# A change to a kernel

A Trainium2 kernel in raw Bass. Each change is traced through the code before it is run; then its result is given, and at the end why.

## The inputs

From the reference program:

~~~python
D_MODEL = 1024
BATCH = 1
SEQ = 512
DEPTH = 2
CHUNK = 64
Q_BLOCK = 128
EPS = 1e-6
NEG_INF = -1e30
MLA_HEADS = 8
QK_NOPE = 64
QK_ROPE = 32
V_HEAD = 64
Q_LORA = 256
KV_LORA = 128
ROPE_THETA = 10000.0
MLA_WIDTH = MLA_HEADS * V_HEAD
POOL_WINDOWS = (2, 4, 8, 16)
POOL_GROUPS = 4
POOL_GROUP_DIM = 64
POOL_WIDTH = POOL_GROUPS * POOL_GROUP_DIM
POOL_MAX_WIN = 16
SGU_BLOCK = 128
SGU_GROUPS = 4
SGU_GROUP_DIM = 64
SGU_WIDTH = SGU_GROUPS * SGU_GROUP_DIM
CONV_K = 3
CONV_WIDTH = 256
N_BRANCH = 4
D_FF = ((8 * D_MODEL + 3 * 256 - 1) // (3 * 256)) * 256
IN_SIZES = (Q_LORA, KV_LORA, QK_ROPE, POOL_WIDTH, SGU_WIDTH, SGU_WIDTH,
            CONV_WIDTH, CONV_WIDTH, CONV_WIDTH, N_BRANCH * D_MODEL)
IN_WIDTH = sum(IN_SIZES)
N_A = DEPTH // 2
N_B = DEPTH - N_A
LEFT_CHUNKS = 8
BAND = (LEFT_CHUNKS + 1) * CHUNK
PAD = LEFT_CHUNKS * CHUNK
D_RNN = D_MODEL
LRU_BLOCKS = 8
LRU_BW = D_RNN // LRU_BLOCKS
CONV_W = 4
LRU_C = 8.0
N_HEADS = 16
HEAD_DIM = D_MODEL // N_HEADS
def setup_inputs(seed=0):
    out = dict(first_inputs(seed))
    for name, value in second_inputs(seed + 1).items():
        if name != "x":
            out[name + "_2"] = value
    return out
def setup_inputs(seed=0):
    import zlib
    import numpy as np
    out = dict(_drawn_inputs(seed))
    spreads = {}
    factors = {'g_cq': 6.738,
     'g_ckv': 4.102,
     'a_norm_2': 4.298,
     'a_conv_b_2': 3.94,
     'a_b_gate_2': 8.0,
     'kv_norm_2': 8.0,
     'k_norm_2': 8.0,
     'b_norm_2': 8.0,
     'b_q_norm_2': 8.0,
     'b_rel_bias_2': 8.0}
    for name, (base, spread) in spreads.items():
        noise = np.random.default_rng([zlib.crc32(name.encode()), seed]).standard_normal(out[name].shape)
        drawn = base * np.exp(spread * noise) if base else spread * noise
        out[name] = __import__('jax').numpy.asarray(drawn.astype(out[name].dtype))
    for name, factor in factors.items():
        out[name] = (out[name] * factor).astype(out[name].dtype)
    return out
~~~

## The kernel

This version passes the check below. Parts that the changes do not touch are left out, as marked.

~~~python
import concourse.bass as bass
from concourse import mybir
from contextlib import ExitStack
F32 = mybir.dt.float32
F32R = mybir.dt.float32r
ALU = mybir.AluOpType
ACT = mybir.ActivationFunctionType
AX = mybir.AxisListType
P = 128
S = 512
D = 1024
DT = D // P
# ... lines 13 to 18 left out
UNIT = 8 * P
WSLOTS = 4
AHEAD = 2
L1 = 2
H1, NOPE, ROPE, VH = 8, 64, 32, 64
QK = NOPE + ROPE
FT = 22
CHUNKS = (8, 8, 6)
U_IN, U_SLOTS, U_YA, U_OUT = 18, 6 * H1 - 1, DT // 2, DT
U_FFN = 2 * FT + DT * len(CHUNKS)
U_LAYER = U_IN + U_SLOTS + U_YA + U_OUT + U_FFN
# ... lines 30 to 39 left out
B2 = L1 * U_LAYER
# ... lines 41 to 46 left out
VCOL, NV = {}, 0
# ... lines 48 to 50 left out
NORMS = {}
# ... lines 52 to 56 left out
    NORMS[_n] = (len(NORMS), _base, _pbase, _t, _pe)
# ... lines 58 to 61 left out
SPLIT, SRC, _at, _src = {}, {}, 0, 0
# ... lines 63 to 67 left out
    SPLIT[_n], SRC[_n] = _at, _src
    _at += _t
    _src += _t * _v
XDONE = {"post_mix0": 0, "post_ffn0": 8, "post_mix1": 16, "post_ffn1": 24, "a_out": 32, "mlp0": 40, "b_out": 48, "mlp1": 56}
def build(nc, xT, w_all, vecs, cossin, win_fix, pool_w, sgu_wT, sgu_b, sgu_g, bias2, outT):
# ... lines 73 to 81 left out
    KB = 1024
    X = at("X", [P, DT, S], F32, room(16 * KB))
    w_hi = at("w_hi", [P, WSLOTS, UNIT], F32R, room(WSLOTS * 4 * KB))
    ow = room(WSLOTS * 4 * KB)
    w_raw = at("w_raw", [P, WSLOTS, UNIT], F32, ow)
    w_lo = at("w_lo", [P, WSLOTS, UNIT], F32R, ow)
    oh = room(32 * KB)
    H_hi = at("H_hi", [P, DT, S], F32R, oh)
    H_lo = at("H_lo", [P, DT, S], F32R, oh + 16 * KB)
# ... lines 91 to 123 left out
    Dn = at("Dn", [P, DT, S], F32, o3)
# ... lines 125 to 134 left out
    ACC = at("ACC", [P, S], F32, og)
    SQ = at("SQ", [P, 2, S], F32, og + 2 * KB)
    G = at("G", [P, 3, S], F32, og)
    XS = at("XS", [P, 2, S], F32, room(4 * KB))
    V = at("V", [P, NV], F32, room(NV * 4))
    CS = at("CS", [P, S], F32, room(2 * KB))
    ident = at("ident", [P, P], F32, room(512))
    ones = at("ones", [P, P], F32, room(512))
# ... lines 143 to 148 left out
    st = at("st", [P, 2, 16], F32, room(128))
# ... lines 150 to 154 left out
    with ctx:
        ps = ctx.enter_context(nc.psum_tensor("ps", [P, 8, S], F32))
        def sem(n):
            return ctx.enter_context(nc.semaphore(n))
        w_loaded = [sem(f"w_loaded{i}") for i in range(WSLOTS)]
        w_hi_ready, w_lo_ready, w_used, unit_out = sem("w_hi_ready"), sem("w_lo_ready"), sem("w_used"), sem("unit_out")
        w_lo_half = sem("w_lo_half")
# ... lines 162 to 165 left out
        x_done = sem("x_done")
        sqp_ready, sq_summed = sem("sqp_ready"), sem("sq_summed")
        g_lin = sem("g_lin")
        gelu_in, cq_root = sem("gelu_in"), sem("cq_root")
        sq_ready, sq_added, ssum_ready, std_ready = sem("sq_ready"), sem("sq_added"), sem("ssum_ready"), sem("std_ready")
        src_ready = sem("src_ready")
        hi_ready = sem("hi_ready")
        lo_ready = sem("lo_ready")
# ... lines 174 to 176 left out
        br_mm, br_act, br_vec = sem("br_mm"), sem("br_act"), sem("br_vec")
        s_ready, max_ready, exp_done, s_free = sem("s_ready"), sem("max_ready"), sem("exp_done"), sem("s_free")
        p_ready, t_done, pt_a, pt_v, pv_done = sem("p_ready"), sem("t_done"), sem("pt_a"), sem("pt_v"), sem("pv_done")
        sig_done = sem("sig_done")
        merged, merged_hi, merged_lo = sem("merged"), sem("merged_hi"), sem("merged_lo")
        f_lin, f_act = sem("f_lin"), sem("f_act")
        lru_act, lru_vec = sem("lru_act"), sem("lru_vec")
        lru_mm, lru_sig, lru_tanh, lru_exp = sem("lru_mm"), sem("lru_sig"), sem("lru_tanh"), sem("lru_exp")
        rec_tap, lru_sq = sem("rec_tap"), sem("lru_sq")
# ... lines 186 to 191 stand in the diff
        bias_loaded = sem("bias_loaded")
        stored = sem("stored")
        def v(name, k=0, n=1):
            return V[:, VCOL[name] + k:VCOL[name] + k + n]
        def f(ap):
            return ap.bitcast(F32)
# ... lines 198 to 207 left out
            t = early[:, u, :] if u < 2 else early2 if u == 2 else probs2[:, u % 4, :]
            return t[:, c:c + n * w[s]]
        def kept_pair(u, s):
            return kept(u, s, 0, 2).rearrange("p (e c) -> p e c", e=2)
# ... lines 212 to 217 stand in the diff
            return ps[:, 4 + k, :] if k < 4 else rec[:, k, :]
        def spare(n):
            return ps[:, 4 + n % 4, :]
        def root_of(n):
            return spare(n) if n >= 4 else lru_t[:, n, :]
        def first_units(l):
            u = l * U_LAYER
            return dict(win=u, slots=u + U_IN, ya=u + U_IN + U_SLOTS, out=u + U_IN + U_SLOTS + U_YA,
                        ffn=u + U_IN + U_SLOTS + U_YA + U_OUT)
# ... lines 227 to 241 left out
        def part(l, h, n):
            return N_PART * l + 1 + S_PARTS[h] + n + 1
# ... lines 244 to 255 left out
        def _(eng):
# ... lines 257 to 273 left out
        def _(eng):
# ... lines 275 to 312 left out
        def _(act):
            def split_weights(u, c):
                if isinstance(u, int) and u >= NU:
                    return
                act.wait_ge(w_loaded[c % WSLOTS], (u - (c % WSLOTS)) * (16 // WSLOTS) + 16)
                nc.scalar.activation(w_hi[:, c % WSLOTS, :], w_raw[:, c % WSLOTS, :], ACT.Copy).then_inc(w_hi_ready, 1)
            def tick(u, c=None):
                split_weights(u + AHEAD, (u if c is None else c) + AHEAD)
            def norm_tile(name, src, ready, k, split, dst):
                n, b, pb, t, on_pe = NORMS[name]
                if ready is x_loaded:
                    act.wait_ge(x_loaded[k], 16)
                else:
# ... lines 326 to 333 stand in the diff
                    act.wait_ge(sq_added, b + k - 1)
                nc.scalar.activation(SQ[:, (b + k) % 2, :], src(k), ACT.Square).then_inc(sq_ready, 1)
                if split:
                    nc.scalar.activation(dst(k), src(k), ACT.Copy, scale=v(name, k)).then_inc(hi_ready, 1)
            def norm(name, src, ready, d, split=None, dst=None, meanwhile=None, by_token=False, after=None):
                n, b, pb, t, on_pe = NORMS[name]
                for k in range(t):
                    norm_tile(name, src, ready, k, split, dst)
                    if after:
                        after(k)
                norm_root(name, d, meanwhile, by_token)
            def norm_root(name, d, meanwhile=None, by_token=False):
                n, b, pb, t, on_pe = NORMS[name]
                if meanwhile:
                    meanwhile()
                act.wait_ge(ssum_ready, n + 1)
                if not on_pe:
                    act.wait_ge(sq_added, b + t)
                if by_token:
# ... lines 353 to 358 stand in the diff
                for k in range(DT):
                    tick(u0 + k)
                    if k:
                        tile(k - 1)
            H_dst = lambda k: H_hi[:, k, :]
            def split_src(name, t, dst, src):
                for k in range(t):
                    act.wait_ge(src_ready, SRC[name] + k + 1)
                    nc.scalar.activation(dst(k), src(k), ACT.Copy).then_inc(hi_ready, 1)
# ... lines 368 to 399 left out
            def gate(l, h, b):
                dst = G[:, b - 1, :] if b else G0[:, h, :]
                act.wait_ge(g_lin, l * 4 * DT + 4 * h + (b or 4))
                nc.scalar.activation(dst, dst, ACT.Sigmoid).then_inc(sig_done, 1)
            def slot(l, h):
# ... lines 405 to 414 left out
                for j in range(4):
                    w = P * (j + 1)
                    i = nc.scalar.activation(probs[:, off:off + w], score(j, 0, w), ACT.Exp, bias=st[:, g % 2, j:j + 1],
                                             scale=QK ** -0.5, accum_out=st[:, g % 2, 4 + j:5 + j])
# ... lines 419 to 439 left out
            def merge_hi(l, m):
                act.wait_ge(merged, l * DT + m + 1)
                nc.scalar.activation(M_hi[:, m, :], XS[:, m % 2, :], ACT.Copy).then_inc(merged_hi, 1)
            act.wait_ge(consts_loaded, 16)
            nc.scalar.activation(hn[:, 0, 0:1], v("eps"), ACT.Copy)
            for l in range(L1):
                U = first_units(l)
                w0 = U["win"]
                def layer_tables():
# ... lines 449 to 459 stand in the diff
                        act.wait_ge(x_loaded[k], 16)
                        nc.scalar.activation(H_hi[:, k, :], X[:, k, :], ACT.Copy, scale=v("pre_mix0", k)).then_inc(hi_ready, 1)
                    split_weights(1, 1)
                    norm("pre_mix0", lambda k: X[:, k, :], x_loaded, D, meanwhile=lambda: (tick(w0 + 1), tick(w0 + 2), layer_tables()),
                         after=lambda k: tick(U["win"]) if k == 3 else None)
                for u in range(w0 + 2 if l else w0 + 3, w0 + 4):
# ... lines 466 to 482 left out
                for t in range(2):
                    for q in range(2):
                        r = slice(64 * q, 64 * q + 64)
                        i = nc.scalar.activation(Y_hi[r, 4 + t, :], ps[r, POOL_BANK[2 * t + q], :], ACT.Copy,
                                                 scale=V[r, VCOL[f"pool_scale{l}"] + t:VCOL[f"pool_scale{l}"] + t + 1])
# ... lines 488 to 498 left out
                for m, u in enumerate((U["ya"], U["ya"] + 1, U["ya"] + 2, None, U["ya"] + 3, None, None, None)):
                    if u is not None:
                        tick(u)
                    merge_hi(l, m)
# ... lines 503 to 518 stand in the diff
                    for j in range(size):
                        e = off + j + l * FT
                        for q in range(2):
                            if 2 * j + q >= ticked:
                                tick(u0 + 2 * j + q if i is None else i * 24 + (u0 + 2 * j + q), u0 + 2 * j + q)
                        e = e if i is None else i * 8 + e
                        act.wait_ge(f_lin, e + 1)
                        nc.scalar.activation(fb[:, j % 2, :], fa[:, j % 2, :], ACT.Silu).then_inc(f_act, 1)
                        act.wait_ge(src_ready, e + (1 + SRC[f"ffn{l}"] - l * FT))
                        nc.scalar.activation(Y_hi[:, j, :], XS[:, j % 2, :], ACT.Copy).then_inc(hi_ready, 1)
                    for m in range(DT):
                        tick(u0 + 2 * size + m if i is None else i * 24 + (u0 + 2 * size + m), u0 + 2 * size + m)
                        if last and m:
                            post_square(f"post_ffn{l}", U["ffn"] + U_FFN - DT, m - 1)
                ffn(8, 0, U["ffn"], 0, 4)
                ffn(8, 0, U["ffn"], 1)
                if l == 0:
                    act.wait_ge(lru_vec, 1)
                    nc.scalar.activation(sp[:, 8:16], sp[:, 0:8], ACT.Exp).then_inc(lru_act, 1)
# ... lines 538 to 547 stand in the diff
            def gates(q):
                if q % 2:
                    act.wait_ge(w_used, U_GATE[q // 2] + 1)
                else:
                    act.wait_ge(lru_mm, q // 2 + 1)
# ... lines 553 to 718 left out
        def _(pe):
            MM = nc.tensor.matmul
            def three(out, wh, wl, xh, xl, start, stop):
                MM(out, wh, xh, start=start, stop=False)
                MM(out, wh, xl, start=False, stop=False)
                return MM(out, wl, xh, start=False, stop=stop)
            def unit(u, c, out, xh, xl, tiles, free, ready=None, squares=None, step=1, made=lo_ready):
                pe.wait_ge(w_lo_ready, u + 1)
                if free is not None:
                    pe.wait_ge(unit_out, free)
                s = c % WSLOTS
                for k in range(tiles):
                    if squares:
                        squares(k)
                    if ready is not None:
# ... lines 734 to 739 stand in the diff
                def product(u, k):
                    s = u % WSLOTS
                    return three(ps[:, s, :], w_hi[:, s, k * P:(k + 1) * P], w_lo[:, s, k * P:(k + 1) * P], xh(k), xl(k), k == 0, k == DT - 1)
                def tile(k):
                    pe.wait_ge(lo_ready, ready + k + 1)
                for k in range(wide):
                    tile(k)
                    for u in range(u0, u0 + n - (1 if k < late else 0)):
                        if late and k == late and u == u0 + n - 1:
                            pe.wait_ge(w_lo_ready, u0 + n)
                            pe.wait_ge(unit_out, u0 + n - 4)
                            for q in range(late):
                                product(u, q)
                        product(u, k)
                    if squares:
                        squares(k)
                for u in range(u0, u0 + n):
                    for k in range(wide, DT):
                        if u == u0:
                            tile(k)
                        m = product(u, k)
                        if u == u0 and squares:
                            squares(k)
                    m.then_inc(w_used, 1)
            Hh, Hl = (lambda k: H_hi[:, k, :]), (lambda k: H_lo[:, k, :])
            Yh, Yl = (lambda k: Y_hi[:, k, :]), (lambda k: Y_lo[:, k, :])
            Mh, Ml = (lambda k: M_hi[:, k, :]), (lambda k: M_lo[:, k, :])
# ... lines 767 to 807 stand in the diff
                    for i in range(j + 1):
                        c0 = col[i] + (j - i) * P
                        m = nc.tensor.transpose(ps[:, at[i], c0:c0 + P], probs_of(j)[:, i * P:(i + 1) * P], ident[:])
                m.then_inc(done, 1)
# ... lines 812 to 933 left out
            def attended(l):
                for q in range(U_YA):
                    u = first_units(l)["ya"] + q
                    pe.wait_ge(w_lo_ready, u + 1)
                    for e in range(2):
                        o = YA0 + 2 * q + e
                        freed(l, o)
                        for k in range(4):
                            if q == 0 and e == 0:
                                pe.wait_ge(lo_ready, SPLIT[f"att{l}"] + k + 1)
                            c0 = (4 * e + k) * P
                            m = three(ps[:, bank(o), :], w_hi[:, u % 4, c0:c0 + P], w_lo[:, u % 4, c0:c0 + P], Y_hi[:, k, :], Y_lo[:, k, :], k == 0, k == 3)
                        m.then_inc(w_used if e else part_mm, 1)
            pe.wait_ge(consts_made, 6)
            for _ in range(20):
                MM(ps[:, 5, 0:P], ones64[:], ident[:], start=True, stop=True)
            pe.wait_ge(consts_made, 12)
            for l in range(L1):
# ... lines 952 to 958 stand in the diff
                    gemm(w0 + 1, 2, Hh, Hl)
                    norm("pre_mix0")
                    gemm(w0 + 3, 2, Hh, Hl)
                norm(f"cq{l}")
                gemm(w0 + 5, 2, Hh, Hl)
                norm(f"ckv{l}")
                gemm(w0 + 7, 3, Hh, Hl)
                pe.wait_ge(unit_out, w0 + 8)
# ... lines 967 to 993 left out
                for i in range(4):
# ... lines 995 to 997 left out
                    MM(o, C_hi[:, 2, t], w_lo[:, u % 4, 0:S], start=False, stop=False)
                    m = MM(o, C_lo[:, 2, t], w_hi[:, u % 4, 0:S], start=False, stop=True)
                m.then_inc(w_used, 1)
                for h in range(H1):
                    slot(l, h)
# ... lines 1003 to 1024 stand in the diff
                if n < 4:
                    pe.wait_ge(unit_out, U_REC[4 + (n - B2) % 4] + 1)
                else:
                    pe.wait_ge(gelu_in, n - 3)
                unit(U_GELU[n], U_GELU[n], ps[:, n % 4, :], Hh, Hl, 8, None)
            def gates(q):
                u = U_GATE[q // 2]
                pe.wait_ge(w_lo_ready, u + 1)
# ... lines 1033 to 1087 left out
            def between(i, at=4):
                def one(k):
                    if k == at:
                        if i % 8 >= 2:
                            head_turn(i - 2)
                        if i % 8:
                            head_sums(i - 1)
                return one
            unit(UK, UK, ps[:, UK % 4, :], Hh, Hl, 8, UK - 3, SPLIT["kv_norm"])
            n, b, pb, t, on_pe = NORMS["kv_norm"]
# ... lines 1098 to 1106 left out
            for half in range(2):
                for q in range(4):
# ... lines 1109 to 1115 left out
                    for k in range(2):
# ... lines 1117 to 1123 left out
                        for i in range(4):
                            t = slice(i * P, (i + 1) * P)
                            first, last = q == 0 and k == 0, q == 3 and k == 1
# ... lines 1127 to 1152 left out
        def _(dve):
            VE = nc.vector
            links = [0]
            def link(ins):
                links[0] += 1
                ins.then_inc(chain, 1)
                dve.wait_ge(chain, links[0])
# ... lines 1160 to 1172 left out
            def add_squares(name, k):
                n, b, pb, t, on_pe = NORMS[name]
                dve.wait_ge(sq_ready, b + k + 1)
                if k == 0:
                    i = VE.tensor_copy(ACC[:], SQ[:, (b + k) % 2, :])
                else:
                    i = VE.tensor_tensor(ACC[:], ACC[:], SQ[:, (b + k) % 2, :], ALU.add)
                i.then_inc(sq_added, 1)
                dve.wait_ge(sq_added, b + k + 1)
            def root(name, dst):
                n, b, pb, t, on_pe = NORMS[name]
                dve.wait_ge(std_ready, n + 1)
                return VE.reciprocal(dst, SQ[:, 0 if on_pe else (b + t) % 2, :])
            def lo_gain(split, k, src, gain, hi, lo):
                dve.wait_ge(hi_ready, SPLIT[split] + k + 1)
                VE.scalar_tensor_tensor(lo, src, gain, f(hi), ALU.mult, ALU.subtract).then_inc(lo_ready, 1)
                dve.wait_ge(lo_ready, SPLIT[split] + k + 1)
            def x_lo(split, gain, k):
                lo_gain(split, k, X[:, k, :], v(gain, k), H_hi[:, k, :], H_lo[:, k, :])
            def norm_x(name, split):
                for k in range(DT):
                    x_lo(split, name, k)
# ... lines 1195 to 1214 stand in the diff
                VE.tensor_tensor(dst, ps[:, u % 4, :], RS[:], ALU.mult).then_inc(unit_out, 1)
                dve.wait_ge(unit_out, u + 1)
            def copy_out(u, dst):
                dve.wait_ge(w_used, u + 1)
                VE.tensor_copy(dst, ps[:, u % 4, :]).then_inc(unit_out, 1)
                dve.wait_ge(unit_out, u + 1)
# ... lines 1221 to 1236 left out
            def inverse(h):
                g = 2 * H1 + h
                dve.wait_ge(exp_done, g + 1)
                if h >= 2:
                    dve.wait_ge(t_done, g - 1)
                VE.reciprocal(st[:, g % 2, 12:16], st[:, g % 2, 4:8]).then_inc(inv_ready, 1)
                dve.wait_ge(inv_ready, h + 1)
# ... lines 1244 to 1292 left out
            def gate(l, h, b):
                u, o = slot_units(l, h)["g"][b], slot_outs(h)["g"][b]
                dst = G[:, b - 1, :] if b else G0[:, h, :]
# ... lines 1296 to 1299 left out
            def conv(l):
# ... lines 1301 to 1368 left out
            for l in range(L1):
                U = first_units(l)
                w0 = U["win"]
# ... lines 1372 to 1449 left out
                dve.wait_ge(w_used, w0 + UV1 + 1)
# ... lines 1451 to 1454 left out
                    slot(l, h)
                attended(l)
                for k in range(U_OUT - 1):
                    copy_out(U["out"] + k, Dn[:, k, :])
# ... lines 1459 to 1467 stand in the diff
                    e_ = (lambda c: c) if i is None else (lambda c: i * 8 + c)
                    for j in range(size):
                        dve.wait_ge(w_used, at_(u0 + 2 * j + 1))
                        VE.tensor_tensor(fa[:, j % 2, :], ps[:, (u0 + 2 * j) % 4, :], RS[:], ALU.mult).then_inc(f_lin, 1)
                        dve.wait_ge(f_lin, e_(l * FT + off + j + 1))
                        dve.sem_inc(unit_out, 1)
                        dve.wait_ge(w_used, at_(u0 + 2 * j + 2))
                        dve.wait_ge(f_act, e_(l * FT + off + j + 1))
                        lk(VE.tensor_tensor(XS[:, j % 2, :], fb[:, j % 2, :], ps[:, (u0 + 2 * j + 1) % 4, :], ALU.mult))
                        dve.sem_inc(unit_out, 1)
                        VE.tensor_tensor(XS[:, j % 2, :], XS[:, j % 2, :], RS[:], ALU.mult).then_inc(src_ready, 1)
                        k0 = SPLIT[f"ffn{l}"] + off + j + 1
                        dve.wait_ge(src_ready, e_(SRC[f"ffn{l}"] + off + j + 1))
# ... lines 1481 to 1487 stand in the diff
                            VE.tensor_copy(Dn[:, m, :], ps[:, c % 4, :]).then_inc(unit_out, 1)
                        else:
                            VE.tensor_tensor(Dn[:, m, :], Dn[:, m, :], ps[:, c % 4, :], ALU.add).then_inc(unit_out, 1)
                        dve.wait_ge(unit_out, at_(c + 1))
# ... lines 1492 to 1498 stand in the diff
                    VE.tensor_scalar(sp[:, 32:40], sp[:, 24:32], 0.0, None, ALU.max).then_inc(lru_vec, 1)
                    dve.wait_ge(lru_vec, 1)
                for i in range(2):
                    ffn(8, U["ffn"], i, 0, link)
                if l == 0:
                    dve.wait_ge(lru_act, 2)
                    link(VE.tensor_tensor(sp[:, 24:32], sp[:, 16:24], sp[:, 32:40], ALU.add))
                    link(VE.tensor_scalar(sp[:, 32:40], sp[:, 24:32], 8.0, None, ALU.mult))
# ... lines 1507 to 1513 stand in the diff
                dve.wait_ge(unit_out, U_REC[k] + 1)
                if k == 6:
                    dve.sem_inc(unit_out, 1)
            def conv(k):
                dve.wait_ge(rec_tap, k + 1)
                for j in (2, 1):
                    link(VE.scalar_tensor_tensor(tapped(k), recp[:, k, j:j + S], v("a_conv", 8 * j + k), tapped(k), ALU.mult, ALU.add))
                VE.scalar_tensor_tensor(rec[:, k, :], recp[:, k, 0:S], v("a_conv", k), tapped(k), ALU.mult, ALU.add).then_inc(src_ready, 1)
# ... lines 1522 to 1544 left out
            def product(n):
                dve.wait_ge(gelu_done, n + 1)
                VE.tensor_tensor(spare(n), lru_t[:, n, :], gelu_g[:, n, :], ALU.mult).then_inc(src_ready, 1)
                dve.wait_ge(src_ready, SRC["lru"] + n + 1)
                if n:
                    lru_lo(n - 1)
# ... lines 1551 to 1718 left out
def lay_out(inp):
# ... lines 1720 to 1728 left out
        at = 0
# ... lines 1730 to 1762 left out
        for size in CHUNKS:
# ... lines 1764 to 1818 left out
    for half in range(2):
        for t in range(2):
            win = (2, 4, 8, 16)[2 * t + half]
# ... lines 1822 to 1841 left out
~~~

## The check

Each version is built for the chip and then run in the instruction-level simulator with its race detector on. The run must end, and the outputs must be finite and agree with the reference within bounds. A version can fail by a data race, a semaphore race, a deadlock, NaN or inf, wrong values, a read of memory that it has not written, or a refusal by the build. The simulator fills memory that was never written with NaN and refuses most reads of bytes that still belong to an earlier tile.

## Change 1, to the kernel above

~~~diff
--- before.py
+++ after.py
@@ -186,6 +186,9 @@
         lru_sum, lru_root, gelu_done = sem("lru_sum"), sem("lru_root"), sem("gelu_done")
         eps_ready = sem("eps_ready")
         post_inv, post_turned = sem("post_inv"), sem("post_turned")
+        half_mm, half_dn, half_sq, half_acc, half_sum, half_std = (
+            sem("half_mm"), sem("half_dn"), sem("half_sq"), sem("half_acc"), sem("half_sum"), sem("half_std"))
+        half_x, half_hi, half_lo, half_sqp = sem("half_x"), sem("half_hi"), sem("half_lo"), sem("half_sqp")
         hn_sq, hn_mm, hn_mean, hn_root, hn_inv, hn_row, hn_turned, hn_done = (
             sem("hn_sq"), sem("hn_mm"), sem("hn_mean"), sem("hn_root"), sem("hn_inv"), sem("hn_row"), sem("hn_turned"), sem("hn_done"))
         inv_ready, scaled_done = sem("inv_ready"), sem("scaled_done")
@@ -212,6 +215,8 @@
         def of_tiles(t, m, u):
             y = t[:, m, :].rearrange("p (q c) -> p q c", c=P)
             return y[:, 0:4:3, :] if u % 2 == 0 else y[:, 1:3, :]
+        def cols2(c):
+            return slice(256 * c, 256 * c + 256)
         def scaled2(u):
             return XS[:, u % 2, 0:2 * P].rearrange("p (q c) -> p q c", c=P)
         def tapped(k):
@@ -326,8 +331,7 @@
                     act.wait_ge(ready[0], ready[1] + k + 1)
                 if on_pe:
                     nc.scalar.activation(dst(k), src(k), ACT.Copy, scale=v(name, k)).then_inc(hi_ready, 1)
-                    if k >= 2:
-                        act.wait_ge(sq_summed, pb // 8 * 7 + k - 1)
+                    act.wait_ge(sq_summed, pb // 8 * 11 + k + 3)
                     nc.scalar.activation(SQ[:, k % 2, :], src(k), ACT.Square).then_inc(sqp_ready, 1)
                     return
                 if b + k >= 2:
@@ -353,6 +357,25 @@
                     nc.scalar.activation(st[:, 1, 8:12], ps[:, 7, 0:4], ACT.Sqrt, bias=v("eps"), scale=1.0 / d).then_inc(std_ready, 1)
                     return
                 nc.scalar.activation(SQ[:, 0 if on_pe else (b + t) % 2, :], ps[:, 7, :], ACT.Sqrt, bias=v("eps"), scale=1.0 / d).then_inc(std_ready, 1)
+            def norm_halves(p, name, then, between):
+                pb = NORMS[then][2]
+                for c in range(2):
+                    for k in range(4):
+                        if c:
+                            act.wait_ge(x_done, XDONE[name] + k + 1)
+                        else:
+                            act.wait_ge(half_x, 4 * p + k + 1)
+                        nc.scalar.activation(H_hi[:, k, cols2(c)], X[:, k, cols2(c)], ACT.Copy, scale=v(then, k)).then_inc(hi_ready if c else half_hi, 1)
+                        if k >= 2:
+                            act.wait_ge(sq_summed, 11 * p + 4 * c + k - 1)
+                        nc.scalar.activation(SQ[:, k % 2, cols2(c)], X[:, k, cols2(c)], ACT.Square).then_inc(sqp_ready if c else half_sqp, 1)
+                        if c == 0 and k == 0:
+                            act.wait_ge(ssum_ready, NORMS[name][0] + 1)
+                            nc.scalar.activation(st[:, 1, 10:12], ps[:, 6, 0:2], ACT.Sqrt, bias=v("eps"), scale=1.0 / D).then_inc(std_ready, 1)
+                between()
+                for k in range(4, DT):
+                    norm_tile(then, lambda k: X[:, k, :], (x_done, XDONE[name]), k, True, H_dst)
+                norm_root(then, D)
             def x_tile(name, done):
                 return lambda k: norm_tile(name, lambda k: X[:, k, :], (x_done, XDONE[done]), k, True, H_dst)
             def tick_and_split(u0, tile):
@@ -449,11 +472,12 @@
                     for dst, src in ((poolw, pool_w), (sguw, sgu_wT), (sgub, sgu_b), (sgug, sgu_g)):
                         act.dma_start(dst[:], src[l]).then_inc(layer_loaded, 16)
                 if l:
-                    act.wait_ge(w_used, U["win"])
-                    act.wait_ge(lo_ready, SPLIT[f"conv{l - 1}"] + 2)
-                    layer_tables()
-                    norm(f"pre_mix{l}", lambda k: X[:, k, :], (x_done, XDONE[f"post_ffn{l - 1}"]), D, True, H_dst,
-                         after=lambda k: tick(U["win"] + 1) if k == 3 else None)
+                    def tables_and_tick():
+                        act.wait_ge(w_used, U["win"])
+                        act.wait_ge(lo_ready, SPLIT[f"conv{l - 1}"] + 2)
+                        layer_tables()
+                        tick(U["win"] + 1)
+                    norm_halves(2 * l - 1, f"post_ffn{l - 1}", f"pre_mix{l}", tables_and_tick)
                 else:
                     split_weights(0, 0)
                     for k in range(DT):
@@ -503,16 +527,24 @@
                 tick(U["out"])
                 def post_square(name, u0, k):
                     norm_tile(name, lambda k: Dn[:, k, :], (unit_out, u0), k, None, None)
-                def post_root(name):
+                def last_tile(p, name, srcs, readies):
+                    n, b, pb, t, on_pe = NORMS[name]
+                    s = (b + DT - 1) % 2
                     nc.scalar.activation(hn[:, 0, 0:1], ones[:, 0:1], ACT.Sqrt)
-                    norm_root(name, D, by_token=True)
+                    act.wait_ge(sq_added, b + DT - 2)
+                    act.wait_ge(*readies[0])
+                    nc.scalar.activation(SQ[:, s, cols2(0)], srcs[0], ACT.Square).then_inc(half_sq, 1)
+                    act.wait_ge(half_sum, p + 1)
+                    nc.scalar.activation(st[:, 1, 8:10], ps[:, 7, 0:2], ACT.Sqrt, bias=v("eps"), scale=1.0 / D).then_inc(half_std, 1)
+                    tick(U["ffn"] if p % 2 == 0 else (l + 1) * U_LAYER)
+                    act.wait_ge(*readies[1])
+                    nc.scalar.activation(SQ[:, s, cols2(1)], srcs[1], ACT.Square).then_inc(sq_ready, 1)
                 for k in range(1, U_OUT):
                     tick(U["out"] + k)
                     post_square(f"post_mix{l}", U["out"], k - 1)
-                norm_tile(f"post_mix{l}", lambda k: ps[:, (U["out"] + k) % 4, :], (w_used, U["out"]), DT - 1, None, None)
-                post_root(f"post_mix{l}")
-                tick(U["ffn"])
-                norm(f"pre_ffn{l}", lambda k: X[:, k, :], (x_done, XDONE[f"post_mix{l}"]), D, True, H_dst, after=lambda k: tick(U["ffn"] + 1) if k == 3 else None)
+                ul = U["out"] + DT - 1
+                last_tile(2 * l, f"post_mix{l}", (ps[:, ul % 4, cols2(0)], Dn[:, DT - 1, cols2(1)]), ((half_mm, 2 * l + 1), (unit_out, ul + 1)))
+                norm_halves(2 * l, f"post_mix{l}", f"pre_ffn{l}", lambda: tick(U["ffn"] + 1))
                 tick(U["ffn"] + 2)
                 tick(U["ffn"] + 3)
                 def ffn(size, off, u0, i, ticked=0, last=False):
@@ -538,10 +570,9 @@
                     act.wait_ge(lru_act, 1)
                     nc.scalar.activation(sp[:, 16:24], sp[:, 8:16], ACT.Ln, bias=1.0).then_inc(lru_act, 1)
                 ffn(6, 16, U["ffn"] + 48, None, 0, True)
-                post_square(f"post_ffn{l}", U["ffn"] + U_FFN - DT, DT - 1)
-                post_root(f"post_ffn{l}")
-                tick((l + 1) * U_LAYER)
-            norm("a_norm", lambda k: X[:, k, :], (x_done, XDONE["post_ffn1"]), D, True, H_dst, after=lambda k: tick(B2 + 1) if k == 3 else None)
+                ul = U["ffn"] + U_FFN - 1
+                last_tile(2 * l + 1, f"post_ffn{l}", (Dn[:, DT - 1, cols2(0)], Dn[:, DT - 1, cols2(1)]), ((half_dn, l + 1), (unit_out, ul + 1)))
+            norm_halves(2 * L1 - 1, f"post_ffn{L1 - 1}", "a_norm", lambda: tick(B2 + 1))
             def rec_hi(k):
                 act.wait_ge(src_ready, SRC["rec"] + k + 1)
                 nc.scalar.activation(Y_hi[:, k, :], rec[:, k, :], ACT.Copy).then_inc(hi_ready, 1)
@@ -734,6 +765,73 @@
                         pe.wait_ge(made, ready + (step * (k + 1)))
                     m = three(out, w_hi[:, s, k * P:(k + 1) * P], w_lo[:, s, k * P:(k + 1) * P], xh(k), xl(k), k == 0, k == tiles - 1)
                 m.then_inc(w_used, 1)
+            def together_halves(p, u0, split):
+                pb = NORMS[split][2]
+                def product(u, k, c=None):
+                    s, cs = u % WSLOTS, slice(0, S) if c is None else cols2(c)
+                    return three(ps[:, s, cs], w_hi[:, s, k * P:(k + 1) * P], w_lo[:, s, k * P:(k + 1) * P], H_hi[:, k, cs], H_lo[:, k, cs], k == 0 and c == 0, k == DT - 1)
+                def squares(k):
+                    pe.wait_ge(sqp_ready, pb + k + 1)
+                    MM(ps[:, 7, :], ones[:], SQ[:, k % 2, :], start=False, stop=k == DT - 1).then_inc(sq_summed if k < DT - 1 else ssum_ready, 1)
+                pe.wait_ge(w_lo_ready, u0 + 2)
+                pe.wait_ge(unit_out, u0 - 1)
+                pe.wait_ge(half_std, p + 1)
+                for c in range(2):
+                    for k in range(4):
+                        if c:
+                            pe.wait_ge(lo_ready, SPLIT[split] + k + 1)
+                        else:
+                            pe.wait_ge(half_lo, 4 * p + k + 1)
+                        for u in range(u0, u0 + 3):
+                            if c == 0 and k == 0 and u == u0 + 2:
+                                pe.wait_ge(w_lo_half, u + 1)
+                            product(u, k, c)
+                        if c:
+                            pe.wait_ge(sqp_ready, pb + k + 1)
+                        else:
+                            pe.wait_ge(half_sqp, 4 * p + k + 1)
+                        MM(ps[:, 7, cols2(c)], ones[:], SQ[:, k % 2, cols2(c)], start=k == 0 and c == 0, stop=False).then_inc(sq_summed, 1)
+                        if c == 0 and k == 1:
+                            inverse_row(p, 1)
+                pe.wait_ge(w_lo_ready, u0 + 3)
+                pe.wait_ge(lo_ready, SPLIT[split] + 5)
+                for u in range(u0, u0 + 3):
+                    product(u, 4)
+                squares(4)
+                for u in range(u0, u0 + 3):
+                    for k in range(5, DT):
+                        if u == u0:
+                            pe.wait_ge(lo_ready, SPLIT[split] + k + 1)
+                        m = product(u, k)
+                        if u == u0:
+                            squares(k)
+                    m.then_inc(w_used, 1)
+            def inverse_row(p, c):
+                pe.wait_ge(post_inv, 2 * p + c + 1)
+                for j in range(2):
+                    m = MM(ps[:, 4 + 2 * c, j * P:(j + 1) * P], st[:, 0, 8 + 2 * c + j:9 + 2 * c + j].to_broadcast([P, P]), ident[:], start=True, stop=True)
+                m.then_inc(post_turned, 1)
+            def last_unit(p, name, u, xh, xl, tiles, at):
+                n, b, pb, t, on_pe = NORMS[name]
+                pe.wait_ge(w_lo_ready, u + 1)
+                pe.wait_ge(unit_out, u - 3)
+                s = u % WSLOTS
+                for c in range(2):
+                    for k in range(tiles):
+                        if c and k == at:
+                            pe.wait_ge(half_acc, p + 1)
+                            pe.wait_ge(std_ready, n)
+                            for j in range(2):
+                                m = MM(ps[:, 7, j:j + 1], ACC[:, j * P:(j + 1) * P], ones[:, 0:1], start=True, stop=True)
+                            m.then_inc(half_sum, 1)
+                        m = three(ps[:, 6 if c else s, cols2(c)], w_hi[:, s, k * P:(k + 1) * P], w_lo[:, s, k * P:(k + 1) * P],
+                                  xh(k)[:, cols2(c)], xl(k)[:, cols2(c)], k == 0, k == tiles - 1)
+                    m.then_inc(w_used if c else half_mm, 1)
+                inverse_row(p, 0)
+                pe.wait_ge(sq_added, b + t)
+                for j in range(2):
+                    m = MM(ps[:, 6, j:j + 1], ACC[:, (2 + j) * P:(3 + j) * P], ones[:, 0:1], start=True, stop=True)
+                m.then_inc(ssum_ready, 1)
             def together(u0, n, xh, xl, ready, squares, wide=5, late=0):
                 pe.wait_ge(w_lo_ready, u0 + n - (1 if late else 0))
                 pe.wait_ge(unit_out, u0 + n - 4 - (1 if late else 0))
@@ -767,41 +865,12 @@
             def gemm(u0, n, xh, xl, tiles=8):
                 for u in range(u0, u0 + n):
                     unit(u, u, ps[:, u % 4, :], xh, xl, tiles, u - 3 if u >= 4 else None)
-            def square_sum(name):
-                n, b, pb, t, on_pe = NORMS[name]
-                def one(k):
-                    if k == 0:
-                        pe.wait_ge(std_ready, n)
-                    pe.wait_ge(sqp_ready, pb + k + 1)
-                    MM(ps[:, 7, :], ones[:], SQ[:, k % 2, :], start=k == 0, stop=k == t - 1).then_inc(sq_summed if k < t - 1 else ssum_ready, 1)
-                return one
             def norm(name):
                 n, b, pb, t, on_pe = NORMS[name]
-                if on_pe:
-                    for k in range(t):
-                        square_sum(name)(k)
-                    return
                 pe.wait_ge(sq_added, b + t)
                 if n:
                     pe.wait_ge(std_ready, n)
                 MM(ps[:, 7, :], ones[:], ACC[:], start=True, stop=True).then_inc(ssum_ready, 1)
-            def keep_awake(n):
-                for _ in range(n):
-                    MM(ps[:, 5, 0:2 * P], ones[:], CS[:, 0:2 * P], start=True, stop=True)
-            def post_norm(p, name):
-                n, b, pb, t, on_pe = NORMS[name]
-                keep_awake(2 if name.startswith("post_mix") else 5)
-                pe.wait_ge(sq_added, b + t)
-                pe.wait_ge(std_ready, n)
-                for j in range(4):
-                    m = MM(ps[:, 7, j:j + 1], ACC[:, j * P:(j + 1) * P], ones[:, 0:1], start=True, stop=True)
-                m.then_inc(ssum_ready, 1)
-                keep_awake(2)
-                pe.wait_ge(post_inv, p + 1)
-                for j in range(4):
-                    m = MM(ps[:, 6, j * P:(j + 1) * P], st[:, 0, 8 + j:9 + j].to_broadcast([P, P]), ident[:], start=True, stop=True)
-                m.then_inc(post_turned, 1)
-                keep_awake(6)
             def turn(probs_of, at, done):
                 col = [0, 0, 0, 256]
                 for j in range(4):
@@ -952,7 +1021,7 @@
                 U = first_units(l)
                 w0 = U["win"]
                 if l:
-                    together(w0, 3, Hh, Hl, SPLIT[f"pre_mix{l}"], square_sum(f"pre_mix{l}"))
+                    together_halves(2 * l - 1, w0, f"pre_mix{l}")
                     gemm(w0 + 3, 2, Hh, Hl)
                 else:
                     unit(w0, w0, ps[:, w0 % 4, :], Hh, Hl, 8, None, SPLIT[f"pre_mix{l}"])
@@ -1003,22 +1072,22 @@
                 attended(l)
                 uo = U["out"]
                 unit(uo, uo, ps[:, uo % 4, :], Mh, Ml, 8, uo - 3, DT * l, made=merged_lo)
-                gemm(uo + 1, U_OUT - 1, Mh, Ml)
-                post_norm(2 * l, f"post_mix{l}")
-                together(U["ffn"], 3, Hh, Hl, SPLIT[f"pre_ffn{l}"], square_sum(f"pre_ffn{l}"))
-                def ffn(size, u0, i, e, first=0):
+                gemm(uo + 1, U_OUT - 2, Mh, Ml)
+                last_unit(2 * l, f"post_mix{l}", uo + U_OUT - 1, Mh, Ml, DT, 4)
+                together_halves(2 * l, U["ffn"], f"pre_ffn{l}")
+                def ffn(size, u0, i, e, first=0, downs=DT):
                     for j in range(first, 2 * size):
                         u = u0 + j if i is None else i * 24 + (u0 + j)
                         unit(u, u0 + j, ps[:, (u0 + j) % 4, :], Hh, Hl, 8, u - 3)
-                    for m in range(8):
+                    for m in range(downs):
                         c = u0 + 2 * size + m
                         u = c if i is None else i * 24 + c
                         unit(u, c, ps[:, c % 4, :], Yh, Yl, size, u - 3, (e if i is None else i * 8 + e) if m == 0 else None)
                 ffn(8, U["ffn"], 0, SPLIT[f"ffn{l}"], 3)
                 ffn(8, U["ffn"], 1, SPLIT[f"ffn{l}"])
-                ffn(6, U["ffn"] + 48, None, SPLIT[f"ffn{l}"] + 16)
-                post_norm(2 * l + 1, f"post_ffn{l}")
-            together(B2, 3, Hh, Hl, SPLIT["a_norm"], square_sum("a_norm"))
+                ffn(6, U["ffn"] + 48, None, SPLIT[f"ffn{l}"] + 16, downs=DT - 1)
+                last_unit(2 * l + 1, f"post_ffn{l}", U["ffn"] + U_FFN - 1, Yh, Yl, 6, 5)
+            together_halves(2 * L1 - 1, B2, "a_norm")
             def rec_unit(k):
                 unit(U_REC[k], U_REC[k], ps[:, (B2 + k) % 4, :], Hh, Hl, 8, B2 + k - 3)
             def gelu_unit(n):
@@ -1195,20 +1264,77 @@
                 for k in range(DT):
                     add_squares(name, k)
                 link(root(name, RS[:]))
-            def post_norm(p, name, then, split):
-                dve.wait_ge(std_ready, NORMS[name][0] + 1)
-                VE.reciprocal(st[:, 0, 8:12], st[:, 1, 8:12]).then_inc(post_inv, 1)
-                dve.wait_ge(post_inv, p + 1)
-                dve.wait_ge(post_turned, p + 1)
-                def part(k):
-                    link(VE.scalar_tensor_tensor(XS[:, k % 2, :], Dn[:, k, :], v(name, k), ps[:, 6, :], ALU.mult, ALU.mult))
-                part(0)
-                for k in range(DT):
+            def post_norm(p, name, then, u, added):
+                n, b, pb, t, on_pe = NORMS[name]
+                s, d = (b + DT - 1) % 2, DT - 1
+                def last_half(c, bank_):
+                    src, dst = ps[:, bank_, cols2(c)], Dn[:, d, cols2(c)]
+                    return VE.tensor_tensor(dst, dst, src, ALU.add) if added else VE.tensor_copy(dst, src)
+                def add_half(c):
+                    return VE.tensor_tensor(ACC[:, cols2(c)], ACC[:, cols2(c)], SQ[:, s, cols2(c)], ALU.add)
+                def inverse(c):
+                    VE.reciprocal(st[:, 0, 8 + 2 * c:10 + 2 * c], st[:, 1, 8 + 2 * c:10 + 2 * c]).then_inc(post_inv, 1)
+                    dve.wait_ge(post_inv, 2 * p + c + 1)
+                def part(k, c):
+                    link(VE.scalar_tensor_tensor(XS[:, k % 2, cols2(c)], Dn[:, k, cols2(c)], v(name, k), ps[:, 4 + 2 * c, 0:256], ALU.mult, ALU.mult))
+                def part_of(k):
+                    two = lambda ap: ap.rearrange("p (c n) -> p c n", c=2)
+                    link(VE.scalar_tensor_tensor(two(XS[:, k % 2, :]), two(Dn[:, k, :]), v(name, k), ps[:, 4:7:2, 0:256], ALU.mult, ALU.mult))
+                def add_half_x(k, c):
+                    VE.tensor_tensor(X[:, k, cols2(c)], X[:, k, cols2(c)], XS[:, k % 2, cols2(c)], ALU.add).then_inc(x_done if c else half_x, 1)
+                    dve.wait_ge(x_done if c else half_x, XDONE[name] + k + 1 if c else 4 * p + k + 1)
+                def lo_half(k, c):
+                    dve.wait_ge(hi_ready if c else half_hi, SPLIT[then] + k + 1 if c else 4 * p + k + 1)
+                    VE.scalar_tensor_tensor(H_lo[:, k, cols2(c)], X[:, k, cols2(c)], v(then, k), f(H_hi[:, k, cols2(c)]), ALU.mult,
+                                            ALU.subtract).then_inc(lo_ready if c else half_lo, 1)
+                    dve.wait_ge(lo_ready if c else half_lo, SPLIT[then] + k + 1 if c else 4 * p + k + 1)
+                dve.wait_ge(half_mm, p + 1)
+                if added:
+                    last_half(0, u % 4).then_inc(half_dn, 1)
+                    dve.wait_ge(half_dn, p // 2 + 1)
+                dve.wait_ge(half_sq, p + 1)
+                add_half(0).then_inc(half_acc, 1)
+                dve.wait_ge(half_acc, p + 1)
+                if not added:
+                    link(last_half(0, u % 4))
+                dve.wait_ge(half_std, p + 1)
+                inverse(0)
+                dve.wait_ge(w_used, u + 1)
+                last_half(1, 6).then_inc(unit_out, 1)
+                dve.wait_ge(unit_out, u + 1)
+                dve.wait_ge(post_turned, 2 * p + 1)
+                part(0, 0)
+                add_half_x(0, 0)
+                dve.wait_ge(sq_ready, b + DT)
+                add_half(1).then_inc(sq_added, 1)
+                dve.wait_ge(sq_added, b + DT)
+                part(1, 0)
+                lo_half(0, 0)
+                add_half_x(1, 0)
+                dve.wait_ge(std_ready, n + 1)
+                inverse(1)
+                part(2, 0)
+                lo_half(1, 0)
+                add_half_x(2, 0)
+                part(3, 0)
+                lo_half(2, 0)
+                add_half_x(3, 0)
+                dve.wait_ge(post_turned, 2 * p + 2)
+                part(0, 1)
+                lo_half(3, 0)
+                for k in range(4):
+                    add_half_x(k, 1)
+                    if k < 3:
+                        part(k + 1, 1)
+                    else:
+                        part_of(4)
+                    lo_half(k, 1)
+                for k in range(4, DT):
                     VE.tensor_tensor(X[:, k, :], X[:, k, :], XS[:, k % 2, :], ALU.add).then_inc(x_done, 1)
                     dve.wait_ge(x_done, XDONE[name] + k + 1)
                     if k + 1 < DT:
-                        part(k + 1)
-                    x_lo(split, then, k)
+                        part_of(k + 1)
+                    x_lo(then, then, k)
                 link(root(then, RS[:]))
             def scaled_out(u, dst):
                 dve.wait_ge(w_used, u + 1)
@@ -1459,9 +1585,7 @@
                     if k:
                         add_squares(f"post_mix{l}", k - 1)
                 add_squares(f"post_mix{l}", DT - 2)
-                add_squares(f"post_mix{l}", DT - 1)
-                copy_out(U["out"] + DT - 1, Dn[:, DT - 1, :])
-                post_norm(2 * l, f"post_mix{l}", f"pre_ffn{l}", f"pre_ffn{l}")
+                post_norm(2 * l, f"post_mix{l}", f"pre_ffn{l}", U["out"] + DT - 1, False)
                 def ffn(size, u0, i, off, lk, last=False):
                     st_ = 24
                     at_ = (lambda c: c) if i is None else (lambda c: i * st_ + c)
@@ -1481,7 +1605,7 @@
                         dve.wait_ge(hi_ready, e_(k0))
                         VE.tensor_tensor(Y_lo[:, j, :], XS[:, j % 2, :], f(Y_hi[:, j, :]), ALU.subtract).then_inc(lo_ready, 1)
                         dve.wait_ge(lo_ready, e_(k0))
-                    for m in range(8):
+                    for m in range(DT - 1 if last else DT):
                         c = u0 + 2 * size + m
                         dve.wait_ge(w_used, at_(c + 1))
                         if i == 0:
@@ -1492,7 +1616,7 @@
                         if last and m:
                             add_squares(f"post_ffn{l}", m - 1)
                     if last:
-                        add_squares(f"post_ffn{l}", DT - 1)
+                        add_squares(f"post_ffn{l}", DT - 2)
                 if l == 0:
                     link(VE.tensor_scalar(sp[:, 24:32], v("a_lam", 0, 8), -1.0, None, ALU.mult))
                     link(VE.tensor_tensor(sp[:, 0:8], sp[:, 24:32], v("a_lam", 0, 8), ALU.min))
@@ -1507,7 +1631,7 @@
                     VE.tensor_scalar(sp[:, 24:32], sp[:, 32:40], -1.0, None, ALU.mult).then_inc(lru_vec, 1)
                     dve.wait_ge(lru_vec, 2)
                 ffn(6, U["ffn"] + 48, None, 16, link, True)
-                post_norm(2 * l + 1, f"post_ffn{l}", *(("a_norm", "a_norm") if l == L1 - 1 else (f"pre_mix{l + 1}", f"pre_mix{l + 1}")))
+                post_norm(2 * l + 1, f"post_ffn{l}", "a_norm" if l == L1 - 1 else f"pre_mix{l + 1}", U["ffn"] + U_FFN - 1, True)
             def rec_out(k):
                 dve.wait_ge(w_used, U_REC[k] + 1)
                 VE.tensor_tensor(recp[:, k, 3:515], ps[:, (B2 + k) % 4, :], RS[:], ALU.mult).then_inc(unit_out, 1)
~~~

### Trace

1. The hunks in order.
- Semaphores: ten new ones, `half_mm` to `half_sqp`.
- `cols2(c)`: columns 0:256 or 256:512.
- ACT `norm_tile`, on_pe branch: the `sq_summed` target becomes `pb // 8 * 11 + k + 3`.
- ACT `norm_halves`: H_hi, SQ, `st[:,1,10:12]`, bank 6.
- ACT `pre_mix1`: uses halves, with layer tables loaded later.
- ACT `last_tile`: `SQ[:, s]`, `st[:,1,8:10]`, bank 7; it replaces the final square and `post_root`.
- ACT end of ffn and `a_norm`: the same scheme.
- PE: `together_halves`, `inverse_row`, `last_unit` (banks u%4, 4, 6, 7). `square_sum`, `keep_awake` and `post_norm` go.
- PE calls: `U_OUT - 2` and `downs=DT - 1`.
- DVE: `post_norm` rewritten (ACC, Dn, XS, X, H_lo, banks u%4, 4, 6); its callers do one unit and one square less.

2. Unit counts. Post-mix: unit `uo`, six from `gemm(uo + 1, U_OUT - 2)`, then `last_unit` at uo+7, so eight. Post-ffn: 48+12+7 units, then ffn+67, and U_FFN = 44+24 = 68. DVE copies seven and adds squares 0..6; `post_norm` does the last half-adds and one `unit_out`. In the last ffn, m runs 0..6 with squares 0..5, then `add_squares(DT - 2)`. ACT still squares 0..6 (m up to 7), then `last_tile`. The counts close.

3. `sq_summed`. `together_halves` raises it 4+4 times, then for k=4,5,6; k=7 raises `ssum_ready`. That is 11 per norm. With p = 0, 1, 2, 3 for pre_ffn0, pre_mix1, pre_ffn1, a_norm, `pb//8` should equal p; the old factor 7 fits the same series. ACT k=4 overwrites SQ[0] and waits 11p+7, the c=1,k=2 sum, which follows c=0,k=2. k=5 waits for 8, k=6 for 9 (square 4), k=7 for 10. In the halves, c=0,k=2 waits 11p+1, c=1,k=2 waits 11p+5, and k=3 one more. Each frees the right half slot.

4. Other counts. `sqp_ready`, `hi_ready`, `lo_ready` and `x_done` get four from c=1 and four from k≥4, so eight per norm. `half_*` per-tile counts are 4p+k+1. `half_mm` is p+1, and ACT's `2 * l + 1` is that for p=2l. `half_dn` rises only for odd p, and `p // 2 + 1` = l+1. `post_inv` and `post_turned` use 2p+c+1.

5. Can the four engines lock? PE finishes c=0 and raises `half_mm`. ACT squares (post-ffn first waits `half_dn` from DVE) and raises `half_sq`; DVE adds and raises `half_acc`; PE at k=4 or 5 raises `half_sum`; ACT raises `half_std`; DVE inverts. PE finishes c=1, raises `w_used`, then waits post_inv 2p+1, already due. DVE copies the second half and raises `unit_out`; ACT squares it; DVE waits post_turned 2p+1, does part(0,0), waits `sq_ready`, adds. PE then gets sq_added b+8 and raises `ssum_ready`. ACT in between needs only `half_x` 4p+1, raised before that add. No cycle.

6. Can the second phase lock? PE's `inverse_row(p, 1)` follows c=0,k=1, so it needs half_lo 4p+2. DVE reaches lo_half(1,0) after `std_ready` and `inverse(1)`; ACT gave `std_ready` at its k=0. DVE waits post_turned 2p+2 only after add_half_x(3,0), by which time lo_half(0..2,0) are issued. lo_half(2,0) needs half_hi 4p+3, which ACT raises before its k=2 square wait. lo_half(3,0) needs ACT past sq_summed 11p+1, from PE's k=0. It closes.

7. Bank u%4. Post-mix: ACT reads `ps[:, ul % 4, cols2(0)]`, and DVE reads the bank only after `half_sq`, so ACT and DVE do not meet. Post-ffn: only DVE reads it. PE meanwhile writes banks 6 and 7. `together_halves` uses banks of u+1, u+2, u+3; the last was unit u-1's, and `unit_out` ≥ u0-1 = u frees it. Unit u+4 waits u+1.

8. Bank 6. PE writes cols 256:512; DVE reads after `w_used`. PE writes cols 0:2 only after sq_added b+8, later in DVE order than that read. ACT reads, then `std_ready`, then DVE's `inverse(1)`, then PE's row. Bank 4: PE's row precedes post_turned 2p+1, and nothing rewrites it until DVE has supplied all `lo_ready` for the norm, which follows `part_of(7)`. In post-mix earlier readers of bank 4 fed `merged`, which `made=merged_lo` waited for in unit uo; the `bank(o)` readers are left out. `part_of` reads banks 4 and 6 through `ps[:, 4:7:2, 0:256]`, shape [P,2,256], one PSUM input, and one instruction may read several banks.

9. Bank 7. The half sum waits `std_ready` n, so the earlier root read is done. `together_halves` waits `half_std` before its first write.

10. Do the half-width groups lose their sums through start flags? In each bank only the matmul with k=0, c=0 has start. The Trainium skill's PSUM page says that this clears the whole 2 KiB bank's bits and that a later write without the flag overwrites where the bit is clear. So c=1,k=0 overwrites cols 256:512 and later k add. The c=0 sums keep their bits, since no second start reaches the bank. Bank 7 behaves likewise. The row and column products in banks 4, 6, 7 are complete groups, so a cleared bit harms nothing.

11. SQ reuse. `last_tile` waits sq_added b+6, which frees slot s. SQ[s,c1] is read by `add_half(1)`. ACT writes that region in `norm_halves` c=1 only after `ssum_ready`, which follows sq_added b+8. SQ[s,c0] was read before `half_acc`, and the other slot by `add_squares(DT - 2)`, earlier still in DVE's waited order. ACC c0 is read by PE while DVE adds only c1.

12. XS, X, H. Each `part` is linked and each add is waited. XS[0,c1] is written by part(0,1) before add_half_x(0,1); part_of(4) writes XS[0] after add_half_x(2,1) has finished. ACT reads X c0 while DVE writes c1, disjoint. H_hi is first rewritten after `half_x`, which follows w_used u+1, so overlays read by the last unit are finished. Dn[7,c0] is now written in post-mix before PE ends c=1; Dn[0..6] were already written during such reading, but the offsets around `o3` are left out.

13. Weights. u0 and u0+1 are covered by w_lo_ready u0+2. For u0+2, k≤3 rests on `w_lo_half` u+1 and k≥4 on w_lo_ready u0+3. The producer of `w_lo_half` is left out. ACT ticks u0 in `last_tile`, splitting u0+2, whose slot needs only unit u-1 done; u0+3 is split in `between` after PE finished u. No lock.

14. Numbers. The [token,1] sums use ACC cols 0:256 for c=0 and 256:512 for c=1. Rows turn back into cols 0:256 of banks 4 and 6, matching `Dn[:, k, cols2(c)]`. Scale 1/D and eps are unchanged.

15. Removed helpers: printed callers of `square_sum`, `post_norm` on PE and `keep_awake` are all replaced. Hidden callers, or another on_pe norm, cannot be seen.

16. No printed line yields a fault. The riskiest access is the `inverse_row(p, 1)` write to bank 6 after four other uses; `pe.wait_ge(post_inv, 2 * p + c + 1)` closes it, since DVE raises it after both reads. What remains is the unseen `w_lo_half` producer, the overlays and hidden callers. The forecast is a pass.

Verdict before the run: it passes the check (chance of passing: 84 in 100).

### Result

The version passed the check. It also gave the right result on a Trainium2 chip.

## Why change 1 passed

A near version failed with a data race:

~~~text
PsumBankConflict: PSUM bank conflict (core 0): Activation READ(ps) and the earlier DVE READ(ps) both use PSUM bank 6, partitions 0-31, and nothing orders them: the earlier instruction is DVE instruction #329 and engine Activation is only synchronized with DVE instructions through #326.
Prior Instruction I-16262 : DVE TensorCopy wait:S[w_used]>=77 out=[dt.float32@Dn_84_set+3840:[[4096, 128], [1, 256]]] in=[dt.float32@ps_set+3328:[[4096, 128], [1, 256]]]  update:S[unit_out]++1
[cut]
~~~

From that version to this one:

~~~diff
--- before.py
+++ after.py
@@ -544,5 +544,5 @@
                     post_square(f"post_mix{l}", U["out"], k - 1)
                 ul = U["out"] + DT - 1
-                last_tile(2 * l, f"post_mix{l}", (ps[:, ul % 4, cols2(0)], ps[:, 6, cols2(1)]), ((half_mm, 2 * l + 1), (w_used, ul + 1)))
+                last_tile(2 * l, f"post_mix{l}", (ps[:, ul % 4, cols2(0)], Dn[:, DT - 1, cols2(1)]), ((half_mm, 2 * l + 1), (unit_out, ul + 1)))
                 norm_halves(2 * l, f"post_mix{l}", f"pre_ffn{l}", lambda: tick(U["ffn"] + 1))
                 tick(U["ffn"] + 2)
@@ -770,5 +770,5 @@
                 def product(u, k, c=None):
                     s, cs = u % WSLOTS, slice(0, S) if c is None else cols2(c)
-                    return three(ps[:, s, cs], w_hi[:, s, k * P:(k + 1) * P], w_lo[:, s, k * P:(k + 1) * P], H_hi[:, k, cs], H_lo[:, k, cs], k == 0, k == DT - 1)
+                    return three(ps[:, s, cs], w_hi[:, s, k * P:(k + 1) * P], w_lo[:, s, k * P:(k + 1) * P], H_hi[:, k, cs], H_lo[:, k, cs], k == 0 and c == 0, k == DT - 1)
                 def squares(k):
                     pe.wait_ge(sqp_ready, pb + k + 1)
@@ -791,5 +791,5 @@
                         else:
                             pe.wait_ge(half_sqp, 4 * p + k + 1)
-                        MM(ps[:, 7, cols2(c)], ones[:], SQ[:, k % 2, cols2(c)], start=k == 0, stop=False).then_inc(sq_summed, 1)
+                        MM(ps[:, 7, cols2(c)], ones[:], SQ[:, k % 2, cols2(c)], start=k == 0 and c == 0, stop=False).then_inc(sq_summed, 1)
                         if c == 0 and k == 1:
                             inverse_row(p, 1)
~~~

The easiest place to break is the last unit's second half. PE writes it to bank 6, columns 256:512, and after `w_used` DVE copies it out with `last_half(1, 6).then_inc(unit_out, 1)`. ACT must square the same values. Here it reads `Dn[:, DT - 1, cols2(1)]` after `(unit_out, ul + 1)`, so it leaves bank 6 alone and starts after the copy.

The near version let ACT read `ps[:, 6, cols2(1)]` on `(w_used, ul + 1)`, the event that also releases DVE. The message names the DVE copy: `wait:S[w_used]>=77` is unit 76 plus one, and offset 3328 is 6*512+256. The ACT instruction is not printed, but is likely this square. Two reads suffice: the message states it, and the Trainium skill's PSUM page counts ACT reads against DVE reads in one bank and quadrant as a collision on the chip.

The near version also had `k == 0` alone as start flag. By that page, the c=1 start would clear the bank's bits, and the first later full-width product (k=4) would overwrite the c=0 sums. `k == 0 and c == 0` prevents this. That fault on its own was not run.

The trace in hindsight. The forecast was right. Step 5 decided it: DVE copies the second half, "raises `unit_out`; ACT squares it". Step 8 orders the later bank 6 uses but never says outright that the square avoids the bank, the point the near version failed on. Step 10 closed the start flags correctly. Steps 8, 12, 13 and 15 left doubts on omitted lines: the `bank(o)` readers, the overlays around `o3`, the producer of `w_lo_half` and hidden callers. The pass settles these for the simulator, and the correct chip run agrees.

To carry over. When a PSUM result is split into halves that two engines consume, check that ACT and DVE are not both released by the same matmul semaphore to read one bank, and that only the first half's first matmul starts a bank that full-width products later accumulate into.
